# A change to a kernel

A Trainium2 kernel in raw Bass. Each change is traced through the code before it is run; then its result is given, and at the end why.

## The inputs

From the reference program:

~~~python
D_MODEL = 1024
BATCH = 1
SEQ = 1024
DEPTH = 1
DEC_BATCH = 1
DEC_SEQ = 512
PAST_LEN = 128
MIX_WIDTH = D_MODEL
HY_WIDTH = MIX_WIDTH // 2
ML_WIDTH = MIX_WIDTH - HY_WIDTH
ML_HEADS = 4
ML_HEAD_DIM = ML_WIDTH // ML_HEADS
ML_CHUNK = 64
HY_ORDER = 2
HY_EMB = 33
HY_BANDS = (HY_EMB - 1) // 2
HY_FILTER_HIDDEN = 64
HY_DECAY_TARGET = 1e-2
HY_FAST_DECAY_PCT = 0.3
HY_SLOW_DECAY_PCT = 1.5
HY_MAX_DECAY = math.log(HY_DECAY_TARGET) / HY_FAST_DECAY_PCT
HY_MIN_DECAY = math.log(HY_DECAY_TARGET) / HY_SLOW_DECAY_PCT
D_FF = 2816
EPS = 1e-6
OFF_Q = 3 * HY_WIDTH
OFF_K = OFF_Q + ML_WIDTH
OFF_V = OFF_K + ML_WIDTH
OFF_O = OFF_V + ML_WIDTH
OFF_G = OFF_O + ML_WIDTH
N_GATE = 4 * ML_HEADS
P_IN = OFF_G + N_GATE
CONV_CH = OFF_V
kernel_name = "hyena_mlstm_parallel_encoder"
F32 = jnp.float32
_drawn_inputs = setup_inputs
def setup_inputs(seed: int = 0) -> dict:
    key = jax.random.key(seed)
    ks = jax.random.split(key, 28)
    nrm = lambda k, shape, scale: jax.random.normal(k, shape, F32) * scale
    is_f = jnp.array([0.0, 1.0, 0.0, 1.0], F32)[None, :, None]
    gate_b = jnp.where(is_f > 0,
                       3.0 + 3.0 * jax.random.uniform(ks[5], (DEPTH, 4, ML_HEADS), F32),
                       0.1 * jax.random.normal(ks[6], (DEPTH, 4, ML_HEADS), F32)).reshape(DEPTH, N_GATE)
    return {
        "x_prompt": nrm(ks[0], (BATCH, SEQ, D_MODEL), 1.0),
        "x_sample": nrm(ks[1], (DEC_BATCH, DEC_SEQ, D_MODEL), 1.0),
        "norm1_g": 1.0 + nrm(ks[2], (DEPTH, D_MODEL), 0.02),
        "w_in": nrm(ks[3], (DEPTH, D_MODEL, P_IN), D_MODEL ** -0.5),
        "conv_w": nrm(ks[4], (DEPTH, 3, CONV_CH), 3 ** -0.5),
        "conv_b": nrm(ks[7], (DEPTH, CONV_CH), 0.02),
        "gate_b": gate_b,
        "filt_w1": nrm(ks[8], (DEPTH, HY_EMB, HY_FILTER_HIDDEN), HY_EMB ** -0.5),
        "filt_b1": nrm(ks[9], (DEPTH, HY_FILTER_HIDDEN), 0.1),
        "filt_freq1": 1.0 + nrm(ks[10], (DEPTH, HY_FILTER_HIDDEN), 0.1),
        "filt_w2": nrm(ks[11], (DEPTH, HY_FILTER_HIDDEN, HY_FILTER_HIDDEN), HY_FILTER_HIDDEN ** -0.5),
        "filt_b2": nrm(ks[12], (DEPTH, HY_FILTER_HIDDEN), 0.1),
        "filt_freq2": 1.0 + nrm(ks[13], (DEPTH, HY_FILTER_HIDDEN), 0.1),
        "filt_w3": nrm(ks[14], (DEPTH, HY_FILTER_HIDDEN, 2 * HY_ORDER * HY_WIDTH), HY_FILTER_HIDDEN ** -0.5),
        "hy_bias": nrm(ks[15], (DEPTH, HY_ORDER, HY_WIDTH), 0.1),
        "ml_norm_g": 1.0 + nrm(ks[16], (DEPTH, ML_WIDTH), 0.02),
        "w_out": nrm(ks[17], (DEPTH, MIX_WIDTH, D_MODEL), MIX_WIDTH ** -0.5),
        "norm2_g": 1.0 + nrm(ks[18], (DEPTH, D_MODEL), 0.02),
        "w_up": nrm(ks[19], (DEPTH, D_MODEL, 2 * D_FF), D_MODEL ** -0.5),
        "ffn_conv_w": nrm(ks[20], (DEPTH, 3, 2 * D_FF), 3 ** -0.5),
        "ffn_conv_b": nrm(ks[21], (DEPTH, 2 * D_FF), 0.02),
        "w_down": nrm(ks[22], (DEPTH, D_FF, D_MODEL), D_FF ** -0.5),
        "final_g": 1.0 + nrm(ks[23], (D_MODEL,), 0.02),
    }
def setup_inputs(seed=0):
    import zlib
    import numpy as np
    out = dict(_drawn_inputs(seed))
    spreads = {}
    factors = {'ml_norm_g': 8.0, 'norm2_g': 4.641, 'ffn_conv_b': 4.463, 'final_g': 2.894}
    for name, (base, spread) in spreads.items():
        noise = np.random.default_rng([zlib.crc32(name.encode()), seed]).standard_normal(out[name].shape)
        drawn = base * np.exp(spread * noise) if base else spread * noise
        out[name] = __import__('jax').numpy.asarray(drawn.astype(out[name].dtype))
    for name, factor in factors.items():
        out[name] = (out[name] * factor).astype(out[name].dtype)
    return out
~~~

## The kernel

This version passes the check below. Parts that the changes do not touch are left out, as marked.

~~~python
import math
from contextlib import ExitStack
import numpy as np
import concourse.bass as bass
from concourse import mybir
from concourse.alu_op_type import AluOpType as ALU
F32, F32R = mybir.dt.float32, mybir.dt.float32r
ACT = mybir.ActivationFunctionType
P = 128
D = 1024
KD = D // P
SEQS = [(0, 1024), (1024, 512)]
T = sum(n for _, n in SEQS)
TT = T // P
CH = 512
# ... lines 16 to 21 left out
KF = FF // P
EPS = 1e-6
CLASSES = 4
N_QK, N_MIX, N_V, N_O = 2 * HEADS, 3 * HY // P, HEADS, HEADS
# ... lines 26 to 31 left out
def pipelined(eng, kinds, stages, first=0, tail=True):
    count, deepest = len(kinds), max(lag for lag, _ in stages) if tail else 0
# ... lines 34 to 38 left out
        for lag, body in stages:
# ... lines 40 to 57 left out
class Phase:
# ... lines 59 to 63 left out
    def sb(self, name, shape, dt=F32):
        return self.ctx.enter_context(self.nc.sbuf_tensor(f"{self.name}_{name}", shape, dt))
    def ps(self, name, shape, dt=F32):
        return self.ctx.enter_context(self.nc.psum_tensor(f"{self.name}_{name}", shape, dt))
    def sem(self, name):
        self.sems.append(self.ctx.enter_context(self.nc.semaphore(f"{self.name}_{name}")))
        return self.sems[-1]
    def pool_dma_sem(self, name):
        return Phase.lasting.enter_context(self.nc.semaphore(f"{self.name}_{name}"))
# ... lines 73 to 84 left out
def three_pass(pe, out, w_hi, w_lo, x_hi, x_lo, first, last, joins=False):
# ... lines 86 to 88 left out
def norm_transpose(block, p, g, ident, ht_hi, ht_lo, bank, junk, x_dram=None, x_sb=None):
# ... lines 90 to 103 left out
    def _(sp):
        sp.dma_start(gain[:, :], g.rearrange("(a d) -> a d", a=1).broadcast_to([P, D])).then_inc(gain_loaded, 16)
        def load(k, b, turn, kind, before):
# ... lines 107 to 185 left out
    for _, n in SEQS:
# ... lines 187 to 198 left out
        self.eng, self.sem, self.count = eng, sem, 0
# ... lines 200 to 205 left out
HC = HY // 2
DIRS = 2
GATE_P = 64
SUB = 64
# ... lines 210 to 259 left out
def plan(streams, work, even=False):
    clock, done, order, at = {}, {}, [], [0] * len(streams)
# ... lines 262 to 275 left out
        start, rank, n, step, engine, time, delay = best
# ... lines 277 to 283 left out
    for _ in range(count):
        pe.transpose(out, ident[:, :], ident[:, :])
class Ahead:
    def __init__(self, nc, w):
        big = SEQS[0][1] // P
# ... lines 289 to 308 left out
        self.y_stored = [w.sem(f"y_stored{st}") for st in range(4)]
# ... lines 310 to 316 left out
def projections_filters_and_gates(nc, x_dram, g, w_tiles, conv_par, gate_bias, fwd, neg_t, rates, par, ident,
                                  qk_d, tok_d, o_d, gates_d, k_d, neg_max_d, fade_d, cols_d, ahead, outer_tab, inner_tab, masks, ml_gain):
    nts = [n // P for _, n in SEQS]
# ... lines 320 to 322 left out
    jobs = [(o, s, half) for o in range(ORDER) for s in range(len(SEQS)) for half in range(2)]
# ... lines 324 to 345 left out
    def work(step):
        kind, a = step[0], step[1:]
        if kind == "load_x":
            ring = 5 if a[0] < nts[0] else 2
            old = a[0] - ring
# ... lines 351 to 356 left out
        if kind == "turn_x":
            n = 2 * a[0] + a[1]
            old = ("low_x", (n - 3) // 2, (n - 3) % 2) if n < 2 * nts[0] else ("low_x", (n - 1) // 2, (n - 1) % 2)
# ... lines 360 to 385 left out
        if kind == "turn":
            at = t_uses.index(step)
            old = t_uses[at - 1]
# ... lines 389 to 418 left out
        if kind == "tap":
            old = [("root", a[0] - 1)] if a[1] == 0 else [("fade", a[0], a[1] - 1)]
# ... lines 421 to 513 left out
    turn_at, done_at, before, last_use = {}, {}, {}, None
    for step in order:
        kind, args = step[0], step[1:]
# ... lines 517 to 522 left out
        elif step in t_uses:
# ... lines 524 to 529 left out
    with ExitStack() as ctx:
# ... lines 531 to 545 left out
        ahead.stored = stored
        ahead.store_counts = {m: [16 * len(range(b, m, 2)) for b in range(2)] for m in (n0 + N_MIX + N_V + N_O + 1, len(tiles) - 1)}
        sem = {x: p.sem(x) for x in (
            "par_loaded const_set gain_loaded gain1_loaded squared_x rooted_x rstd_ready xn_ready turned_x high_x low_x w_high w_low multiplied centred half_step u_ready "
            "turned t_copied activated hid_loaded hid_done hid_step sined h2_loaded h2_high h2_low "
            "f_loaded w3_step w3_high w3_low tapped decay_ready decayed fixed squared added summed rooted biased step staged k_ready k_copied "
            "gates_loaded g_act g_dve soft own_ready past_ready m_ready a_ready top_ready exp_done col_turned col_copied g_stored").split()}
# ... lines 553 to 559 left out
            both = f.sb("both", [P, 2, nts[0], HC])
# ... lines 561 to 616 left out
        with nc.Block() as block:
            @block.sync
            def _(sp):
                def load_x(k):
                    buf, loaded, _ = x_of(k)
                    ring = 5 if k < nts[0] else 2
                    if k == nts[0]:
                        sp.dma_start(gain1[:, :], g.rearrange("(a d) -> a d", a=1).broadcast_to([P, D])).then_inc(sem["gain1_loaded"], 16)
                    if k % nts[0] >= ring or (k > nts[0] and k - nts[0] >= ring):
                        sp.wait_ge(sem["xn_ready"], k - ring + 1)
# ... lines 627 to 650 left out
                def store_k(c, ri, cls):
                    v = trans_at[c, ri, cls]
                    o, s, half = jobs[c]
                    s_n = sns[s]
                    sp.wait_ge(sem["k_copied"], v + 1)
                    for u2 in range(2):
                        sp.dma_start(k_d[s][o, cls * s_n:(cls + 1) * s_n, half, ri * SUB:(ri + 1) * SUB, u2, :].rearrange("k j e -> j k e"),
                                     kout[v % outs][u2 * SUB:(u2 + 1) * SUB, 0:s_n, :]).then_inc(k_stored[v % outs], 16)
# ... lines 659 to 674 left out
                def load_ahead(n):
                    if n == 0:
                        sp.wait_ge(sem["multiplied"], n0)
                        for s in range(len(SEQS)):
                            sp.dma_start(ahead.otab[s][:, :, :], outer_tab[s]).then_inc(ahead.otab_loaded, 16)
                        sp.dma_start(ahead.mask[:, :, :], masks).then_inc(ahead.const_loaded, 16)
                        sp.dma_start(ahead.gm[:, :], ml_gain).then_inc(ahead.const_loaded, 16)
                    elif n <= len(inner_tiles):
                        s, t = inner_tiles[n - 1]
                        sp.dma_start(ahead.tab[s][:, t, :, :, :], inner_tab[s][:, t]).then_inc(ahead.tab_loaded[s], 16)
                    elif n == z_from - 1:
                        sp.wait_ge(sem["exp_done"], 4)
                        sp.dma_start(fade_d, fade[:, :]).then_inc(sem["g_stored"], 16)
# ... lines 688 to 694 stand in the diff
                        for j in range(4):
                            sp.dma_start(ahead.cols[j][:, :, :, :], cols_d[j]).then_inc(ahead.const_loaded, 16)
                        for d in range(DIRS):
                            sp.dma_start(ahead.fade[:, d, :, :], fade_d[32 * d:32 * d + HEADS, :].rearrange("(a h) t -> a h t", a=1
                                         ).broadcast_to([P, HEADS, TT])).then_inc(ahead.const_loaded, 16)
                inner_tiles = [(s, t) for s in range(len(SEQS)) for t in range(len(spectral_classes(s)))]
                z_from = N_MIX + 4
# ... lines 702 to 728 left out
            def _(pool):
                def store(i):
                    s, k = tiles[i]
                    t0, n, nt = rows_cols(i)
                    kind, b, first = kind_of(i), i % 2, t0 // P
                    if kind in ("mix", "v"):
                        pool.wait_ge(sem["t_copied"], turn_at[i, nt // quad - 1] + 1)
# ... lines 736 to 759 left out
            def _(pe):
# ... lines 761 to 778 left out
                def product(i, c, kq):
# ... lines 780 to 798 left out
                    if ("product", i, c, kq) == last_product(i):
                        last.then_inc(sem["multiplied"], 1)
                def turn(i, q):
# ... lines 802 to 817 left out
                def tap(c, tt):
                    o, s, half = jobs[c]
# ... lines 820 to 837 left out
                def transform(c, ri, cls):
                    o, s, half = jobs[c]
# ... lines 840 to 866 left out
            def _(act):
                def square_x(k):
                    buf, loaded, turn = x_of(k)
# ... lines 870 to 886 left out
                        act.wait_ge(sem["multiplied"], i - 1)
# ... lines 888 to 892 left out
                    act.wait_ge(sem["multiplied"], i + 1)
# ... lines 894 to 928 left out
                def decay_of(c, tt):
                    o, s, half = jobs[c]
# ... lines 931 to 973 left out
            def _(dve):
                ch, hid, gch = Chain(dve, sem["step"]), Chain(dve, sem["hid_step"]), Chain(dve, sem["g_dve"])
# ... lines 976 to 994 left out
                def gather(i):
# ... lines 996 to 1007 left out
                    dve.wait_ge(sem["multiplied"], i + 1)
# ... lines 1009 to 1070 left out
                def add_bias(c):
                    o, s, half = jobs[c]
# ... lines 1073 to 1077 left out
                    dve.tensor_tensor(brow[:, :], root[0:1, :], bias[:, o, half * HC:(half + 1) * HC], ALU.mult).then_inc(sem["biased"], 1)
                    dve.wait_ge(sem["biased"], 2 * c + 1)
                    dve.wait_ge(sem["squared"], taps_before[c + 1])
                    dve.scalar_tensor_tensor(both[0:1, 0, 0, :], brow[:, :], 1.0 / SEQS[s][1], both[0:1, 0, 0, :],
                                             ALU.mult, ALU.add).then_inc(sem["biased"], 1)
# ... lines 1083 to 1123 left out
                def copy_k(c, ri, cls):
# ... lines 1125 to 1129 left out
                    dve.tensor_tensor(kout[v % outs][:, 0:s_n, :], cbank[:, 1 + v % 2, 0:s_n * HC].rearrange("p (k c) -> p k c", k=s_n),
                                      scale_row[c % 2][:, :, :].broadcast_to([P, s_n, HC]), ALU.mult).then_inc(sem["k_copied"], 1)
# ... lines 1132 to 1152 left out
                def maximum():
# ... lines 1154 to 1157 left out
                    dve.tensor_scalar(top[:, :], top[:, :], -1.0, None, ALU.mult).then_inc(sem["top_ready"], 1)
# ... lines 1159 to 1168 left out
                def past_weights():
                    low = tiled(top)
                    for rows, cols, back in scans():
                        c0, c1, edge = cols.start // P, cols.stop // P, 0 if back else P - 1
                        to, of = (slice(c0, c1 - 1), slice(c0 + 1, c1)) if back else (slice(c0 + 1, c1), slice(c0, c1 - 1))
                        dve.tensor_tensor(tiled(past)[rows, to, :], low[rows, to, :],
                                          low[rows, of, edge:edge + 1].broadcast_to([32, c1 - c0 - 1, P]), ALU.subtract)
                        last = dve.tensor_tensor(fade[rows, to], low[rows, to, edge], low[rows, of, edge], ALU.subtract)
                    last.then_inc(sem["past_ready"], 1)
                run({"scale_x": scale_x, "low_x": low_x, "low_w": low_w, "gather": gather, "argument": argument, "low_h2": low_h2,
                     "sum_w3": sum_w3, "low_w3": low_w3, "fade": decayed_tap, "add_bias": add_bias, "stage": stage, "copy_k": copy_k,
                     "forget": forget, "sum_f": sum_f, "input": input_gate, "top": running_top, "maximum": maximum,
                     "own": own_weights, "past": past_weights})
def long_convolutions_and_heads(nc, k_d, qk_d, tok_d, o_d, neg_max_d, ident, y_d, ahead, w_out):
# ... lines 1183 to 1194 stand in the diff
    quads_before = [t // quad for t in tiles_before]
    links_before = [t - j for j, t in enumerate(tiles_before)]
    def blocks(st):
        return range(nts[streams[st][0]])
    def carried(d, s, tt):
        return tt > 0 if d == 0 else tt < nts[s] - 1
    def outwards(s):
        nt = nts[s]
        return [x for i in range(nt // 2) for x in (nt // 2 - 1 - i, nt // 2 + i)]
# ... lines 1204 to 1217 stand in the diff
            if b < nb:
                conv.append(("join", 0.9, o, st, b))
            if b >= 2:
# ... lines 1221 to 1256 stand in the diff
    def keys_of(j):
        return [x for i in range(nts[jobs[j][1]] // quad)
                for x in [("weigh", 0.5, j, quad * i + t) for t in range(quad)] + [("keys", 1.4, j, i)]]
    def spread(one, other):
        out, at = [], 0
        for i, x in enumerate(one):
            out.append(x)
# ... lines 1264 to 1280 left out
    share = (sum(x[1] for x in heads) - gaps) / sum(x[1] for x in conv[leading:] if x[0] != "gap")
    schedule, credit, spent, at = [], 0.0, 0.0, 0
    for n, x in enumerate(conv):
        if x[0] == "gap":
            credit += x[1]
        else:
            schedule.append((x[0],) + x[2:])
            credit += share * x[1] if n >= leading else 0
        while at < len(heads) and spent < credit:
            schedule.append((heads[at][0],) + heads[at][2:])
# ... lines 1291 to 1302 stand in the diff
        return len(vy) % 8, vy[-8] if len(vy) >= 8 else None
    def take(bank, key, release):
        head_bank[bank, key], before[bank, key] = oldest()
        vy.append(release)
    for step in schedule:
        kind, args = step[0], step[1:]
        if kind == "split":
            v_at[args] = len(v_at)
            vy_of[step], before[args] = oldest()
            vy.append(("v_copied", len(v_at)))
# ... lines 1313 to 1340 left out
    with ExitStack() as ctx:
        p = Phase(nc, ctx, "mix")
        big = max(nts)
        p.sb("ahead", [P, ahead.size])
        z_slot, otab, tab, mask, gm, fade = ahead.z, ahead.otab, ahead.tab, ahead.mask, ahead.gm, ahead.fade
        a_cols, floor_cols, own_cols, past_cols = ahead.cols
        p.sb("sample", [P, 4 * big * HC])
        split_slot, class_slot = [None, ahead.split1], [None, ahead.classes1]
        kf = [p.sb(f"kf{b}", [P, 2, HC]) for b in range(ring)]
        og = p.sb("og", [P, T])
        gate_slot = [p.sb("gate0", [P, big, HC]), p.sb("gate1", [P, big // 2, HC])]
# ... lines 1352 to 1358 stand in the diff
        def split(st):
            i, b0 = slot(st)
            return split_slot[i][:, b0:b0 + len(blocks(st)), :, :]
        def classes(st):
            i, b0 = slot(st)
            return class_slot[i][:, 2 * b0:2 * (b0 + len(blocks(st))), :]
        prod = [p.sb(f"prod{b}", [P, 2, 2, HC]) for b in range(2)]
        q, k = (p.sb(x, [P, T]) for x in ("q", "k"))
        v = p.sb("v", [P, TT, W])
        e = [p.sb(f"e{d}", [P, TT, P]) for d in range(DIRS)]
        keys = [p.sb(f"keys{d}", [P, big, HD]) for d in range(DIRS)]
        state = p.sb("state", [P, big, DIRS, W])
# ... lines 1371 to 1381 stand in the diff
        z_loaded, y_stored, tab_loaded, head_stored = ahead.z_loaded, ahead.y_stored, ahead.tab_loaded, ahead.head_stored
        to_classes = [p.sem(f"to_classes{st}") for st in range(len(streams))]
        to_split = [[p.sem(f"to_split{st}_{b}") for b in blocks(st)] for st in range(len(streams))]
        k_loaded = [p.sem(f"k_loaded{b}") for b in range(ring)]
        gate_loaded = [p.sem(f"gate_loaded{b}") for b in range(2)]
        head_loaded, og_loaded = ([p.sem(f"{x}{s}") for s in range(len(SEQS))] for x in ("head_loaded", "og_loaded"))
# ... lines 1388 to 1396 stand in the diff
                    handlers[step[0]](*step[1:])
        with nc.Block() as block:
            @block.sync
            def _(sp):
                def load_k(g):
                    o, st, t = pairs[g]
                    s, half = streams[st]
                    sp.dma_start(kf[g % ring][:, :, :], k_d[s][o, t, half, :, :, :]).then_inc(k_loaded[g % ring], 16)
                def load_gate(o, st):
# ... lines 1406 to 1418 stand in the diff
                    if (o, b) == (1, 0):
# ... lines 1420 to 1426 stand in the diff
                    sp.wait_ge(sem["g_copied"], last_pair[o, st] + 1)
                    for b in blocks(st):
                        sp.dma_start(split(st)[:, b, :, :].rearrange("p h e -> p (h e)"),
                                     classes(st)[b::len(blocks(st)), :, :].rearrange("w (t h) e -> w t (h e)", h=2)
                                     ).then_inc(to_split[st][b], 16)
                def load_after(g):
                    if g + ring < len(pairs):
                        sp.wait_ge(sem["multiplied"], g + 1)
                        load_k(g + ring)
# ... lines 1436 to 1444 stand in the diff
                    first = t0 // P
                    if h:
                        sp.wait_ge(sem["attended"], DIRS * tiles_before[j - 1])
                    for d in range(DIRS):
                        sp.dma_start(e[d][:, first:first + nts[s], :].rearrange("p t q -> p (t q)"),
                                     neg_max_d[32 * d + h:32 * d + h + 1, t0:t0 + n].broadcast_to([P, n])).then_inc(head_loaded[s], 16)
                    sp.dma_start(k[:, t0:t0 + n], qk_d[HEADS + h, :, t0:t0 + n]).then_inc(head_loaded[s], 16)
                    sp.dma_start(q[:, t0:t0 + n], qk_d[h, :, t0:t0 + n]).then_inc(head_loaded[s], 16)
                    sp.dma_start(v[:, first:first + nts[s], 0:HD], tok_d[first:first + nts[s], :, 3 * HY + h * HD:3 * HY + (h + 1) * HD
                                                                        ].rearrange("t p c -> p t c")).then_inc(head_loaded[s], 16)
                def load_o(j):
                    h, s = jobs[j]
                    t0, n = SEQS[s]
                    if h:
                        sp.wait_ge(head_stored[s], 16 * h)
                    sp.dma_start(og[:, t0:t0 + n], o_d[h, :, t0:t0 + n]).then_inc(og_loaded[s], 16)
                def store_head(j):
                    h, s = jobs[j]
                    t0, n = SEQS[s]
                    sp.wait_ge(sem["scaled"], quads_before[j + 1])
# ... lines 1465 to 1476 stand in the diff
                        sp.dma_start(ahead.so_raw[b][:, :, :], y_d[:, :, t * P:(t + 1) * P].rearrange("k p t -> p k t")).then_inc(ahead.so_loaded[b], 16)
                def all_stored(m):
                    for b in range(2):
                        sp.wait_ge(ahead.stored[b], ahead.store_counts[m][b])
                    if m == max(ahead.store_counts):
                        sp.wait_ge(ahead.last_stored, 16)
                total_stored = max(ahead.store_counts)
                all_stored(total_stored)
                sp.wait_ge(sem["const_set"], 2)
                load_head(0)
                for step in schedule:
# ... lines 1488 to 1506 stand in the diff
                        gate_after(*args)
                    elif kind == "load_z":
                        load_z(*args)
                    elif kind == "load":
                        load_head(*args)
                    elif kind == "store_head":
                        store_head(*args)
                        if 0 < args[0] < len(jobs) - 1:
                            load_o(args[0] + 1)
                        if args[0] == len(jobs) - 2:
                            load_first_outputs()
            @block.gpsimd
            def _(pool):
                pool.memset(v[:, :, HD:W], 1.0).then_inc(sem["const_set"], 1)
                pool.memset(eps[:, :], EPS).then_inc(sem["const_set"], 1)
                pool.wait_ge(ahead.const_loaded, 128)
                def add_mask(j):
                    h, s = jobs[j]
                    first = SEQS[s][0] // P
                    pool.wait_ge(head_loaded[s], 80 * (h + 1))
                    for d in range(DIRS):
# ... lines 1528 to 1538 stand in the diff
                    if release:
                        pe.wait_ge(sem[release[0]], release[1])
                def split_tile(o, st, b):
                    s, _ = streams[st]
                    out = vyacc[vy_of["split", o, st, b]]
                    if o == 0:
                        pe.wait_ge(z_loaded[st], 16)
                    else:
                        pe.wait_ge(sem["z_ready"], y_at[0, st, b] + 1)
# ... lines 1548 to 1551 left out
                def forward(g):
                    o, st, t = pairs[g]
                    s, _ = streams[st]
                    if t == 0:
                        pe.wait_ge(tab_loaded[s], 16 * n_tiles[s])
# ... lines 1557 to 1562 left out
                def inverse(g):
                    o, st, t = pairs[g]
                    s, _ = streams[st]
                    pe.wait_ge(sem["multiplied"], g + 1)
# ... lines 1567 to 1573 left out
                def join_tile(o, st, b):
# ... lines 1575 to 1580 left out
                    last.then_inc(sem["y_ready"], 1)
                def turn_tile(st, b):
                    out = vyacc[vy_of["turn", st, b]]
                    pe.wait_ge(sem["z_ready"], y_at[1, st, b] + 1)
# ... lines 1585 to 1604 left out
                def link(j, i):
                    h, s = jobs[j]
                    nt, first, name = nts[s], SEQS[s][0] // P, "bc"[i % 2]
# ... lines 1608 to 1613 left out
                def attend(j, i):
                    h, s = jobs[j]
                    t0, first = SEQS[s][0], SEQS[s][0] // P
# ... lines 1617 to 1633 left out
                pe.wait_ge(ahead.otab_loaded, 16 * len(SEQS))
# ... lines 1635 to 1640 left out
            def _(act):
# ... lines 1642 to 1644 left out
                def copy_classes(g):
                    o, st, t = pairs[g]
                    act.wait_ge(sem["g_ready"], g + 1)
                    act.activation(classes(st)[:, 2 * t:2 * t + 2, :], vyacc[vy_of["inverse", g]][:, :, :], ACT.Copy).then_inc(sem["g_copied"], 1)
# ... lines 1649 to 1651 left out
                def copy_turned(st, b):
                    act.wait_ge(sem["transposed"], t_at[st, b] + 1)
                    if b == 0:
                        for back in to_split[st]:
                            act.wait_ge(back, 16 * ORDER)
                    for x in range(HC // P):
                        last = act.activation(turned(st)[:, x, :, b], vyacc[vy_of["turn", st, b]][:, 0, x * P:(x + 1) * P], ACT.Copy)
                    last.then_inc(sem["copied"], 1)
                def store_turned(st):
                    s, half = streams[st]
                    t0, n = SEQS[s]
                    act.wait_ge(sem["copied"], t_at[st, len(blocks(st)) - 1] + 1)
                    for x in range(HC // P):
                        act.dma_start(y_d[half * (HC // P) + x, :, t0:t0 + n], turned(st)[:, x, :, :].rearrange(
                            "p t b -> p (t b)")).then_inc(y_stored[st], 16)
                def weigh_tile(j, tt):
                    h, s = jobs[j]
                    tile = SEQS[s][0] // P + tt
                    if (j, tt) == (0, 0):
                        act.wait_ge(sem["const_set"], 2)
                        act.wait_ge(ahead.const_loaded, 128)
                    if tt == 0:
                        act.wait_ge(sem["diag_ready"], DIRS * (j + 1))
# ... lines 1675 to 1677 left out
                def scale_keys(j, i):
                    h, s = jobs[j]
                    first = SEQS[s][0] // P
# ... lines 1681 to 1688 left out
                def age(j, i):
                    h, s = jobs[j]
                    first, tt = SEQS[s][0] // P, outwards(s)[i]
                    for d, name in ((0, "a"), (1, "c")):
                        if carried(d, s, tt):
                            act.wait_ge(sem["attended"], DIRS * (tiles_before[j] + i) + d + 1)
                            act.activation(state[:, tt, d, :], bank(name, "attend", j, i)[:, 0:W], ACT.Copy,
                                           scale=past_cols[:, first + tt, d, h:h + 1]).then_inc(sem["aged"], 1)
                def magnitude(j):
                    nt = nts[jobs[j][1]]
                    act.wait_ge(sem["combined"], DIRS * tiles_before[j + 1])
# ... lines 1700 to 1704 left out
                run({"split": copy_split, "inverse": copy_classes, "turn": copy_turned, "store": store_turned,
                     "weigh": weigh_tile, "keys": scale_keys, "attend": age, "magnitude": magnitude, "root": root})
            @block.vector
            def _(dve):
                ch = Chain(dve, sem["norm_step"])
                def multiply(g):
                    dve.wait_ge(k_loaded[g % ring], 16 * (g // ring + 1))
                    dve.wait_ge(sem["x_ready"], g + 1)
                    if g >= 2:
# ... lines 1714 to 1722 stand in the diff
                        dve.wait_ge(gate_loaded[i], 16 * (n + 1))
                    dve.wait_ge(sem["y_ready"], y_at[o, st, b] + 1)
                    dve.tensor_tensor(z(st)[:, b, :], vyacc[vy_of["join", o, st, b]][:, 0, :], gate_slot[i][:, b, :],
                                      ALU.mult).then_inc(sem["z_ready"], 1)
                def weigh(j, i):
# ... lines 1728 to 1730 left out
                    if (j, i) == (0, 0):
                        dve.wait_ge(ahead.const_loaded, 128)
# ... lines 1733 to 1738 left out
                def add_state(j, i):
                    h, s = jobs[j]
                    nt, first = nts[s], SEQS[s][0] // P
# ... lines 1742 to 1755 left out
                def combine(j, i):
                    h, s = jobs[j]
                    first, tt = SEQS[s][0] // P, outwards(s)[i]
                    n = tiles_before[j] + i
                    for d, name in ((0, "a"), (1, "c")):
                        dve.wait_ge(sem["attended"], DIRS * n + d + 1)
# ... lines 1762 to 1768 left out
                def shares(j):
                    h, s = jobs[j]
                    nt, first = nts[s], SEQS[s][0] // P
# ... lines 1772 to 1776 left out
                def weight(j, d):
                    nt = nts[jobs[j][1]]
                    if d == 0:
                        dve.wait_ge(sem["combined"], DIRS * tiles_before[j + 1])
# ... lines 1781 to 1792 left out
                def unit(j):
# ... lines 1794 to 1796 left out
                    dve.tensor_tensor(part_of(j, 0), part_of(j, 0), rs[:, 0:nt].unsqueeze(2).broadcast_to([P, nt, HD]),
                                      ALU.mult).then_inc(sem["normed"], 1)
                def scale(j, i):
# ... lines 1800 to 1805 left out
                    dve.scalar_tensor_tensor(og[:, cs], bank("b", "turn_head", j, i), gm[:, h:h + 1], og[:, cs],
                                             ALU.mult, ALU.mult).then_inc(sem["scaled"], 1)
# ... lines 1808 to 1815 left out
CHAINS = {"p1": (0, True), "p2": (0, False), "p6": (1, True), "p7": (1, False), "p4": (1, False), "p5": (2, True), "p3": (2, False)}
# ... lines 1817 to 1819 left out
def output_and_mlp(nc, ahead, y_d, x_dram, g, w_tiles, conv_par, ident, s_d, w_quads, t_d, x_d, final_g, outs):
    half, KQ = D // 2, KF // 2
    n_slots, n_raw, n_rows, n_own = 22, 6, 3, 2
    n_tiles, pieces = 2 * KF, KD // 2
    KH = KD // 2
    big, small = (n for _, n in SEQS)
# ... lines 1826 to 1842 left out
    def work(step):
        kind, a = step[0], step[1:]
# ... lines 1845 to 1919 left out
        if kind == "high_a":
# ... lines 1921 to 1923 left out
            first = {"a11": [("low_w", n_tiles - 2)], "a12": [("low_w", n_tiles - 1)], "s23": [("product", n_tiles - 2, pieces - 1)]}.get(q, [last_small])
# ... lines 1925 to 2072 left out
    with ExitStack() as ctx:
# ... lines 2074 to 2079 left out
        sem = {x: p.sem(x) for x in names}
# ... lines 2081 to 2089 left out
        y_stored = [p.pool_dma_sem(f"y_stored{b}") for b in range(2)]
# ... lines 2091 to 2221 left out
        with nc.Block() as block:
# ... lines 2223 to 2263 left out
                        sp.wait_ge(sem["multiplied"], n_tiles)
# ... lines 2265 to 2287 left out
                        sp.wait_ge(sem["multiplied"], n_tiles)
# ... lines 2289 to 2326 left out
            def _(pool):
# ... lines 2328 to 2336 left out
                def sum_s(m, n):
                    first, second = ([g[:, h * CH:(h + 1) * CH] for g in gt] for h in range(2))
# ... lines 2339 to 2384 left out
                    pool.wait_ge(sem["y_ready"], f + 1)
# ... lines 2386 to 2423 left out
                        act.wait_ge(sem["multiplied"], i - 1)
# ... lines 2425 to 2429 left out
                    act.wait_ge(sem["multiplied"], i + 1)
# ... lines 2431 to 2455 left out
                        act.wait_ge(sem["multiplied"], n_tiles)
                    elif q == "s23":
                        act.wait_ge(sem["multiplied"], n_tiles - 1)
# ... lines 2459 to 2469 left out
                            act.wait_ge(sem["multiplied"], n_tiles)
# ... lines 2471 to 2702 left out
                    dve.scalar_tensor_tensor(y[f % 2][:, :], side_of(f), y_rstd[:, f:f + 1], y_gain[:, :], ALU.mult, ALU.mult).then_inc(sem["y_ready"], 1)
# ... lines 2704 to 2708 left out
            def _(pe):
# ... lines 2710 to 2740 left out
                        last.then_inc(sem["multiplied"], 1)
                def turn_q(j, q):
# ... lines 2743 to 2748 left out
                    k, first = ns + 2 * j + (q in ("b12", "b22")), KH if q in ("b21", "b22") else 0
# ... lines 2750 to 2753 left out
                def prod(k, x):
                    q, at, other = OPERANDS[x]
                    first = CHAINS[x][1]
# ... lines 2757 to 2791 left out
def encoder(nc, a, out_prompt, out_sample):
# ... lines 2793 to 2806 left out
    with ExitStack() as whole:
# ... lines 2808 to 2816 left out
        ahead = Ahead(nc, w)
# ... lines 2818 to 2823 left out
def laid_out(inputs):
    get = {n: np.asarray(v) for n, v in inputs.items()}
# ... lines 2826 to 2845 left out
    def pairs(m):
# ... lines 2847 to 2875 left out
~~~

## The check

Each version is built for the chip and then run in the instruction-level simulator with its race detector on. The run must end, and the outputs must be finite and agree with the reference within bounds. A version can fail by a data race, a semaphore race, a deadlock, NaN or inf, wrong values, a read of memory that it has not written, or a refusal by the build. The simulator fills memory that was never written with NaN and refuses most reads of bytes that still belong to an earlier tile.

## Change 1, to the kernel above

~~~diff
--- before.py
+++ after.py
@@ -688,7 +688,7 @@
                         for b in range(2):
                             sp.wait_ge(stored[b], 16 * len(range(b, n0 + 1 + N_MIX, 2)))
                     elif z_from <= n < z_from + 3:
-                        st, s, half, z = ((0, 0, 0, ahead.z[0]), (2, 1, 0, ahead.z[1][:, 0:nts[1], :]), (3, 1, 1, ahead.z[1][:, nts[1]:, :]))[n - z_from]
+                        st, s, half, z = ((0, 0, 0, ahead.z[1]), (2, 1, 0, ahead.z[0][:, 0:nts[1], :]), (3, 1, 1, ahead.z[0][:, nts[1]:, :]))[n - z_from]
                         sp.dma_start(z[:, :, :], token_rows(tok_d, s, 2 * HY + half * HC, HC)).then_inc(ahead.z_loaded[st], 16)
                     elif n == z_from + 3:
                         sp.wait_ge(sem["g_stored"], 96)
@@ -1183,12 +1183,18 @@
     streams = [(s, half) for s in range(len(SEQS)) for half in range(2)]
     nts = [n // P for _, n in SEQS]
     n_tiles = [len(spectral_classes(s)) for s in range(len(SEQS))]
-    turns = [(0, 0), (0, 2), (0, 3), (1, 0), (1, 2), (1, 3), (0, 1), (1, 1)]
-    pairs = [(o, st, t) for o, st in turns for t in range(n_tiles[streams[st][0]])]
+    turns = [(0, 2), (0, 3), (0, 0), (1, 2), (1, 3), (0, 1), (1, 0), (1, 1)]
+    n_pairs = [n_tiles[s] for s, _ in streams]
+    early = n_pairs[0] // 2
+    runs = [(0, 2, 0, n_pairs[2]), (0, 3, 0, n_pairs[3]), (0, 0, 0, n_pairs[0]), (1, 2, 0, n_pairs[2]), (1, 3, 0, n_pairs[3]),
+            (1, 0, 0, early), (0, 1, 0, n_pairs[1]), (1, 0, early, n_pairs[0]), (1, 1, 0, n_pairs[1])]
+    pairs = [(o, st, t) for o, st, first, end in runs for t in range(first, end)]
     last_pair = {(o, st): max(g for g, pair in enumerate(pairs) if pair[:2] == (o, st)) for o, st in turns}
     first_pair = {(o, st): min(g for g, pair in enumerate(pairs) if pair[:2] == (o, st)) for o, st in turns}
+    sharers = {0: [x for x in turns if x[1] < 2], 1: [x for x in turns if x[1] >= 2]}
     lag, ring = 2, 3
-    turn_at = {(0, 0): 12, (0, 2): 16, (0, 3): 20, (1, 0): 28, (1, 2): 32, (1, 3): 36}
+    turn_at = {(0, 2): 8, (0, 3): 12, (0, 0): 20, (1, 2): 24}
+    load_at = {2: ("load_gate", 0, 2), 3: ("load", 1), 4: ("load_o", 0), 8: ("load_gate", 0, 0), 10: ("load_o", 1)}
     jobs = [(h, s) for h in range(HEADS) for s in (1, 0)]
     quad, W = 4, HD + 1
     tiles_before = [sum(nts[s] for _, s in jobs[:j]) for j in range(len(jobs) + 1)]
@@ -1204,14 +1210,21 @@
     conv = []
     def split_all(o, st):
         conv.extend([("split", 0.9, o, st, b) for b in blocks(st)])
-    def pair_step(g, count):
-        if g - lag >= 0 and (g - lag) < len(pairs):
-            conv.append(("inverse", 1.8, g - lag))
-            for o, st in turns:
-                if last_pair[o, st] == g - lag:
-                    conv.append(("back", 0, o, st))
-        if g < count:
+    def inverse_of(g):
+        conv.append(("inverse", 1.8, g))
+        for o, st in turns:
+            if last_pair[o, st] == g:
+                conv.append(("back", 0, o, st))
+    def pair_steps(first, end):
+        for g in range(first, end):
+            if g - lag >= first:
+                inverse_of(g - lag)
             conv.append(("forward", 0.9, g))
+            for turn in turns:
+                if turn_at.get(turn) == g:
+                    join_all(*turn)
+        for g in range(end - lag, end):
+            inverse_of(g)
     def join_all(o, st):
         nb = len(blocks(st))
         for b in range(nb + 2):
@@ -1221,36 +1234,21 @@
                 conv.append(("split", 0.9, 1, st, b - 2) if o == 0 else ("turn", 0.3, st, b - 2))
         if o == 1:
             conv.append(("store", 0, st))
-    for st in (0, 2, 3):
+    for st in (2, 3, 0):
         split_all(0, st)
     leading = len(conv)
     conv.append(("gap", 3.2))
-    alone = first_pair[0, 1]
-    for g in range(alone):
-        pair_step(g, alone)
-        for turn in turns:
-            if turn_at.get(turn) == g:
-                join_all(*turn)
-                if turn == (1, 0):
-                    conv.append(("load_z", 0, 1))
-    conv.append(("gap", 3))
+    pair_steps(0, first_pair[0, 1])
+    join_all(1, 3)
+    conv.append(("load_z", 0, 1))
+    conv.append(("gap", 6))
     split_all(0, 1)
+    conv.append(("gap", 8))
+    pair_steps(first_pair[0, 1], first_pair[1, 1])
+    join_all(0, 1)
+    join_all(1, 0)
     conv.append(("gap", 5))
-    for g in range(alone, first_pair[1, 1] + lag):
-        pair_step(g, first_pair[1, 1])
-        for turn in turns:
-            if turn_at.get(turn) == g:
-                join_all(*turn)
-    conv.append(("gap", 9))
-    join_all(0, 1)
-    conv.append(("gap", 9))
-    for g in range(first_pair[1, 1], len(pairs)):
-        if g >= first_pair[1, 1] + lag:
-            pair_step(g, len(pairs))
-        else:
-            conv.append(("forward", 0.9, g))
-    for g in range(len(pairs), len(pairs) + lag):
-        pair_step(g, len(pairs))
+    pair_steps(first_pair[1, 1], len(pairs))
     conv.append(("gap", 9))
     join_all(1, 1)
     heads = []
@@ -1291,12 +1289,6 @@
             spent += heads[at][1]
             at += 1
     schedule += [(x[0],) + x[2:] for x in heads[at:]]
-    for n, step in enumerate(schedule):
-        if step[0] == "load":
-            near = [m for m in range(n, min(n + 12, len(schedule))) if schedule[m][0] == "back"]
-            if near:
-                schedule.insert(near[-1], schedule.pop(n))
-                break
     v_at, y_at, t_at, vy = {}, {}, {}, []
     before, vy_of, head_bank = {}, {}, {}
     def oldest():
@@ -1352,7 +1344,7 @@
         class_slot[0] = p.sb("classes0", [P, 2 * big, HC])
         split_slot[0] = p.sb("split0", [P, big, 2, HC])
         def slot(st):
-            return (0, 0) if st < 2 else (1, (st - 2) * big // 2)
+            return (1, 0) if st == 0 else (0, 0 if st == 1 else (st - 2) * big // 2)
         def z(st):
             i, b0 = slot(st)
             return z_slot[i][:, b0:b0 + len(blocks(st)), :]
@@ -1371,11 +1363,12 @@
         den, rden = p.sb("den", [P, big, DIRS]), p.sb("rden", [P, big, DIRS])
         ss, rs = p.sb("ss", [P, big]), p.sb("rs", [P, big])
         eps = p.sb("eps", [P, 1])
+        kf_turned = [p.sb(f"kf_turned{b}", [P, 2, HC]) for b in range(ring)]
         vyacc = [p.ps(f"vyacc{b}", [P, 2, HC]) for b in range(8)]
         def bank(x, *step):
             return vyacc[head_bank[x, step]][:, :, :].rearrange("p a c -> p (a c)")
         names = ("v_ready v_copied x_ready multiplied g_ready g_copied "
-                 "y_ready z_ready transposed copied "
+                 "y_ready z_ready transposed copied k_exchanged "
                  "const_set diag_ready scored k_turned k_copied exp_ready weighted linked stated attended aged combined "
                  "abs_ready norm_step squared rooted_head normed turned scaled").split()
         sem = {x: p.sem(x) for x in names}
@@ -1388,9 +1381,8 @@
         def cols(half):
             return slice(half * HC, (half + 1) * HC)
         def gate_of(o, st):
-            i = slot(st)[0]
-            same = [x for x in turns if slot(x[1])[0] == i]
-            return i, same.index((o, st))
+            i = 0 if st < 2 else 1
+            return i, sharers[i].index((o, st))
         def run(handlers):
             for step in schedule:
                 if step[0] in handlers:
@@ -1406,13 +1398,13 @@
                     s, half = streams[st]
                     i, n = gate_of(o, st)
                     if n:
-                        earlier = [x for x in turns if slot(x[1])[0] == i][n - 1]
+                        earlier = sharers[i][n - 1]
                         sp.wait_ge(sem["z_ready"], y_at[earlier + (len(blocks(earlier[1])) - 1,)] + 1)
                     sp.dma_start(gate_slot[i][:, 0:nts[s], :], token_rows(tok_d, s, o * HY + half * HC, HC)).then_inc(gate_loaded[i], 16)
                 def load_z(st):
                     s, half = streams[st]
-                    if st == 1:
-                        sp.wait_ge(sem["transposed"], t_at[0, len(blocks(0)) - 1] + 1)
+                    for old in (2, 3):
+                        sp.wait_ge(sem["transposed"], t_at[old, len(blocks(old)) - 1] + 1)
                     sp.dma_start(z(st), token_rows(tok_d, s, 2 * HY + half * HC, HC)).then_inc(z_loaded[st], 16)
                 def shuffle_classes(o, st, b):
                     sp.wait_ge(sem["v_copied"], v_at[o, st, b] + 1)
@@ -1420,7 +1412,8 @@
                         for back in to_split[st]:
                             sp.wait_ge(back, 16)
                     if (o, st, b) == (0, 1, 0):
-                        sp.wait_ge(y_stored[0], 16 * (HC // P))
+                        for old in (2, 3):
+                            sp.wait_ge(y_stored[old], 16 * (HC // P))
                     sp.dma_start(classes(st)[b::len(blocks(st)), :, :].rearrange("w (t h) e -> w t (h e)", h=2),
                                  split(st)[:, b, :, :].rearrange("p h e -> p (h e)")).then_inc(to_classes[st], 16)
                 def shuffle_split(o, st):
@@ -1436,9 +1429,8 @@
                 def gate_after(o, st, b):
                     if b == len(blocks(st)) - 1:
                         i, n = gate_of(o, st)
-                        same = [x for x in turns if slot(x[1])[0] == i]
-                        if n + 1 < len(same):
-                            load_gate(*same[n + 1])
+                        if n + 1 < len(sharers[i]):
+                            load_gate(*sharers[i][n + 1])
                 def load_head(j):
                     h, s = jobs[j]
                     t0, n = SEQS[s]
@@ -1465,12 +1457,11 @@
                     sp.dma_start(y_d[HY // P + h, :, t0:t0 + n], og[:, t0:t0 + n]).then_inc(head_stored[s], 16)
                 def load_out_weights(n):
                     if n == 0:
-                        for st in (2, 3):
-                            sp.wait_ge(y_stored[st], 16 * (HC // P))
+                        sp.wait_ge(y_stored[0], 16 * (HC // P))
                     sp.dma_start(ahead.wo_raw[:, n, :, :], w_out[n // (KD // 2), n % (KD // 2), :, :, :]).then_inc(ahead.wo_loaded[n], 16)
                 def load_first_outputs():
                     sp.wait_ge(head_stored[1], 16 * HEADS)
-                    for st in (2, 3):
+                    for st in (2, 3, 0):
                         sp.wait_ge(y_stored[st], 16 * (HC // P))
                     for b in range(2):
                         t = SEQS[1][0] // P + b
@@ -1488,19 +1479,17 @@
                     kind, args = step[0], step[1:]
                     if kind == "split":
                         shuffle_classes(*args)
-                        if args == (0, 0, nts[0] - 1):
+                        if args == (0, 2, nts[1] - 1):
                             for g in range(ring):
                                 load_k(g)
-                        if args == (0, 3, nts[1] - 1):
-                            load_head(1)
-                            load_gate(0, 0)
-                            load_o(0)
-                            load_gate(0, 2)
-                            load_o(1)
                     elif kind == "forward":
                         load_after(*args)
-                        if pairs[args[0]][:2] == (1, 1):
-                            load_out_weights(pairs[args[0]][2])
+                        if args[0] in load_at:
+                            kind, *of = load_at[args[0]]
+                            {"load": load_head, "load_gate": load_gate, "load_o": load_o}[kind](*of)
+                        first = args[0] - len(pairs) + n_pairs[1] - 2
+                        for n in [first] * (0 <= first) + [KD - 2, KD - 1] * (first == KD - 3):
+                            load_out_weights(n)
                     elif kind == "back":
                         shuffle_split(*args)
                     elif kind == "join":
@@ -1528,11 +1517,29 @@
                         part = e[d][:, first:first + nts[s], :]
                         pool.tensor_tensor(part, part, mask[:, d:d + 1, :].broadcast_to([P, nts[s], P]),
                                            ALU.add).then_inc(sem["diag_ready"], 1)
+                def exchange(g):
+                    pool.wait_ge(k_loaded[g % ring], 16 * (g // ring + 1))
+                    if g >= ring:
+                        pool.wait_ge(sem["multiplied"], g - ring + 1)
+                    if masked:
+                        pool.wait_ge(sem["diag_ready"], DIRS * masked)
+                    if g:
+                        pool.wait_ge(sem["k_exchanged"], 2 * g)
+                    pool.tensor_copy(kf_turned[g % ring][0:SUB, :, :], kf[g % ring][SUB:P, :, :]).then_inc(sem["k_exchanged"], 1)
+                    pool.wait_ge(sem["k_exchanged"], 2 * g + 1)
+                    pool.tensor_copy(kf_turned[g % ring][SUB:P, :, :], kf[g % ring][0:SUB, :, :]).then_inc(sem["k_exchanged"], 1)
                 add_mask(0)
-                add_mask(1)
+                masked, exchanged = 1, ring
+                for g in range(ring):
+                    exchange(g)
                 for step in schedule:
-                    if step[0] == "load":
-                        add_mask(*step[1:])
+                    if step[0] == "forward" and step[1] + ring < len(pairs):
+                        exchange(step[1] + ring)
+                        exchanged = step[1] + ring + 1
+                    elif step[0] == "attend" and step[2] == 0 and step[1] + 1 < len(jobs):
+                        pool.wait_ge(sem["k_exchanged"], 2 * exchanged)
+                        add_mask(step[1] + 1)
+                        masked = step[1] + 2
             @block.tensor
             def _(pe):
                 def free(release):
@@ -1714,9 +1721,8 @@
                         dve.wait_ge(sem["g_ready"], g - 1)
                     x, kk = vyacc[vy_of["forward", g]], kf[g % ring]
                     dve.tensor_tensor(prod[g % 2][:, :, 0, :], x[:, :, :], kk[:, :, :], ALU.mult)
-                    dve.tensor_tensor(prod[g % 2][0:SUB, :, 1, :], x[0:SUB, :, :], kk[SUB:P, :, :], ALU.mult)
-                    dve.tensor_tensor(prod[g % 2][SUB:P, :, 1, :], x[SUB:P, :, :], kk[0:SUB, :, :],
-                                      ALU.mult).then_inc(sem["multiplied"], 1)
+                    dve.wait_ge(sem["k_exchanged"], 2 * (g + 1))
+                    dve.tensor_tensor(prod[g % 2][:, :, 1, :], x[:, :, :], kf_turned[g % ring][:, :, :], ALU.mult).then_inc(sem["multiplied"], 1)
                 def finish(o, st, b):
                     i, n = gate_of(o, st)
                     if b == 0:
~~~

### Trace

1. Hunks in order.
 - Earlier phase: the early z loads swap `ahead.z[0]` and `ahead.z[1]`.
 - Turn order: `turns`, `runs`, `pairs`, `sharers`, `turn_at` and `load_at` are new, and (1,0) is cut into two runs.
 - Conv list: `pair_steps` and `inverse_of` replace `pair_step`; the joins, `load_z` and gaps move; the block that moved a "load" next to a "back" goes.
 - `slot`: st 0 now has slot 1; sts 1, 2 and 3 share slot 0.
 - New `kf_turned` ring (three [P,2,256] fp32) and semaphore `k_exchanged`.
 - Gates use `sharers`; waits in `load_z`, `shuffle_classes`, `load_out_weights` and `load_first_outputs` change.
 - SP triggers: first loads come from `load_at`, and output weights start two pairs into (1,1).
 - Pool: `exchange` is added, and `add_mask(j+1)` moves to attend(j,0).
 - DVE: two half-partition products become one over 128 partitions.

2. Pair numbers. Classes are [P, 2*big, HC] with two entries per pair, which gives 8 and 4 pairs per turn. `runs` gives (0,2) 0-3, (0,3) 4-7, (0,0) 8-15, (1,2) 16-19, (1,3) 20-23, (1,0) 24-27, (0,1) 28-35, (1,0) 36-39, (1,1) 40-47: 48 pairs, each once. So `first_pair[0,1]` = 28 and `first_pair[1,1]` = 40.

3. Is every back before its join, and every split before its forward? With lag 2, `last_pair[0,2]` = 3 is inverted at g=5 and joined at 8. (0,3): 7, 9, 12. (0,0): 15, 17, 20. (1,2): 19, 21, 24. (1,3): 23 is inverted at 25 and joined after pair 27. The second splits come inside the first joins: (1,2) at 8 before 16, (1,3) at 12 before 20, (1,0) at 20 before 24, (1,1) after 39 before 40. `pair_steps(28, 40)` flushes 38 and 39, so back(1,0) precedes `join_all(1, 0)`. Consistent.

4. Slot shapes. The old st 2 and 3 filled eight blocks of slot 1, so eight for st 0 fit there. Slot 0 holds st 2 at 0 and st 3 at 4, and later st 1 at 0-7. The swapped early loads match `z(st)`: st 0 in `z[1]`, st 2 in `z[0][:, 0:4]`, st 3 in the rest. The split run of (1,0) leaves results in slot 1 while (0,1) uses slot 0, so the interleaving does not share classes.

5. Is st 1 written over sts 2 and 3 too early? `load_z(1)` waits for `sem["transposed"]` past the last turn of both, which is the last reader of their z. The PE split of (0,1) follows join(1,3) in PE order, and the skill's PSUM page says matmuls complete in program order; ACT's copy into split slot 0 follows the PE split it copies. Classes slot 0 is written after `sp.wait_ge(y_stored[old], 16 * (HC // P))`, 32 for each of 2 and 3, and those stores follow `act.wait_ge(back, 16 * ORDER)`. Ordered.

6. Gates. `sharers[0]` is (0,0),(0,1),(1,0),(1,1) and `sharers[1]` is (0,2),(0,3),(1,2),(1,3); the joins run in these orders. First loads sit at forwards 8 and 2, before joins at 20 and 8. Later ones come from `gate_after` and wait for the earlier turn's last `z_ready`. Loaded count 16*(n+1) agrees with `finish`.

7. Output weights. `first` = g - 42: g=42 gives 0, and g=47 gives 5 plus 6 and 7, so all eight once. "sample" is 4*8*256 elements, exactly the split and classes of slot 1. The wait is now `y_stored[0]`; st 0 is that slot's only owner, and its store follows its turn, join and backs. `load_first_outputs` waits for 2 and 3 (the y_d it reads) and also 0.

8. Exchange, first trips. Who writes `kf_turned`? `exchange(g)` copies 64:128 to 0:64 and back, both in SBUF fp32, legal for GpSimd; all 128 partitions are covered. After g=0 the semaphore is 2; DVE's multiply(0) waits for 2*(0+1) = 2. The second copy waits for 2g+1, so the two increments are ordered. At g=3 the pool waits for `multiplied` 1, so slot 0 has been read; at g=47, for 45. `kf` is reloaded with g+3 after `multiplied` g+1, and that multiply waited for both copies, so the pool's reads have ended. No race here. The product operands are PSUM x and SBUF `kf_turned`: one PSUM tensor input, as the skill's PSUM page allows.

9. Can the pool's queue close a cycle? exchange(g+3) follows forward g, and multiply(g+3) needs it; SP's load_k(g+3) waits only for multiply(g). Closed for the convolution alone. Now attend(0,0): the pool stops in `add_mask(1)` until load_head(1), which SP issues after `load_after(3)`, needing `multiplied` 4. That needs exchange(3), done at forward 0. So the pool may stop straight after forward 0 and SP still arrives. The leading credit of 3.2 is used by four weighs and one keys step (3.4), so attend(0,0) does not precede forward 0 if job 0's keys lead the list; the list itself is left out.

10. Later jobs: `load_head(j+1)` waits for attends through job j-1, and the pool asks for it at attend(j,0). A cycle would need load(j+1) several forwards after attend(j,0), or weigh(j+1,0) several forwards ahead of it. The heads list deciding this is left out. ACT's weigh waits for `diag_ready` 2*(j+2), which the pool supplies without waiting for ACT directly; the count agrees with jobs masked in order. Open, but nothing printed shows a cycle.

11. `load_first_outputs` at store_head(6) now waits for st 0's store. SP must by then have done back(1,0) and the (1,0) gate. By printed weights these lie near three quarters of conv, while job 7 alone is 8 of 48 head tiles, so store_head(6) should come later. `load_o(0)` and (1) sit at forwards 4 and 10, early for their jobs.

12. Space: `kf_turned` adds 3 * 2 KiB = 6 KiB per partition; the total cannot be formed from printed lines.

13. Weighing. Buffer moves, gate order, reuse waits and exchange counts all close. The riskiest new access is DVE's read of `kf_turned`, closed by `dve.wait_ge(sem["k_exchanged"], 2 * (g + 1))` and, for reuse, by the pool's wait on `multiplied`. What remains is a possible queue cycle around the moved masks, and the 6 KiB. A pass is forecast.

Verdict before the run: it passes the check (chance of passing: 71 in 100).

### Result

The version passed the check. It also gave the right result on a Trainium2 chip.

## Why change 1 passed

A near version failed with a data race:

~~~text
RaceCondition: Serialization hazard (Pool instruction with Q7 core 4 reading SBUF partitions 64-79 then Pool instruction with Q7 core 0 reading SBUF partitions 64-79): the earlier instruction is Pool instruction #116 and engine Pool is only synchronized with Pool instructions through #114 when the current instruction issues; two Q7 cores both reading, or both writing, the same 16 SBUF partitions at the same time can corrupt data and hang the Pool engine (seen on trn2 hardware). Make the Pool engine wait for the earlier instruction's completion before it issues the current one.
Earlier instruction:
[cut]
~~~

From that version to this one:

~~~diff
--- before.py
+++ after.py
@@ -1522,7 +1522,13 @@
                     if g >= ring:
                         pool.wait_ge(sem["multiplied"], g - ring + 1)
-                    pool.tensor_copy(kf_turned[g % ring][0:SUB, :, :], kf[g % ring][SUB:P, :, :])
+                    if masked:
+                        pool.wait_ge(sem["diag_ready"], DIRS * masked)
+                    if g:
+                        pool.wait_ge(sem["k_exchanged"], 2 * g)
+                    pool.tensor_copy(kf_turned[g % ring][0:SUB, :, :], kf[g % ring][SUB:P, :, :]).then_inc(sem["k_exchanged"], 1)
+                    pool.wait_ge(sem["k_exchanged"], 2 * g + 1)
                     pool.tensor_copy(kf_turned[g % ring][SUB:P, :, :], kf[g % ring][0:SUB, :, :]).then_inc(sem["k_exchanged"], 1)
                 add_mask(0)
+                masked, exchanged = 1, ring
                 for g in range(ring):
                     exchange(g)
@@ -1530,6 +1536,9 @@
                     if step[0] == "forward" and step[1] + ring < len(pairs):
                         exchange(step[1] + ring)
+                        exchanged = step[1] + ring + 1
                     elif step[0] == "attend" and step[2] == 0 and step[1] + 1 < len(jobs):
+                        pool.wait_ge(sem["k_exchanged"], 2 * exchanged)
                         add_mask(step[1] + 1)
+                        masked = step[1] + 2
             @block.tensor
             def _(pe):
@@ -1713,5 +1722,5 @@
                     x, kk = vyacc[vy_of["forward", g]], kf[g % ring]
                     dve.tensor_tensor(prod[g % 2][:, :, 0, :], x[:, :, :], kk[:, :, :], ALU.mult)
-                    dve.wait_ge(sem["k_exchanged"], g + 1)
+                    dve.wait_ge(sem["k_exchanged"], 2 * (g + 1))
                     dve.tensor_tensor(prod[g % 2][:, :, 1, :], x[:, :, :], kf_turned[g % ring][:, :, :], ALU.mult).then_inc(sem["multiplied"], 1)
                 def finish(o, st, b):
~~~

The easiest break is on the Pool queue, between `add_mask` and `exchange`. The settled rule is that Q7 cores are counted from the start partition of the operand. The mask addition covers 128 partitions from 0, so its core 4 reads 64-79. The copy from `kf[g % ring][SUB:P, :, :]` starts at 64, so its core 0 reads 64-79. The Trainium skill's GPSIMD page says consecutive Pool instructions are not a barrier between cores. The message adds that two cores both reading the same 16 partitions at the same time can corrupt data and hang the engine; it speaks of partitions, and here the mask addition and the copy read different buffers.

The near version put no completion wait between them. Its message, core 4 and then core 0 on 64-79, names a mask addition followed by the first copy: in this Pool block a copy of 64 partitions uses only cores 0 to 3, so only a mask addition reads with core 4, and only the first copy reads 64-79 with core 0.

Here `pool.wait_ge(sem["diag_ready"], DIRS * masked)` holds the copy until every mask so far is done: 2 after `add_mask(0)`. The other directions close too. `2 * g + 1` separates the two copies, `2 * g` separates one exchange from the next, and `2 * exchanged` precedes a later mask. Since each exchange now increments twice, DVE waits for `2 * (g + 1)`. The version passed the check and gave the right result on a Trainium2 chip.

The trace in hindsight. Step 8 decided most of the forecast: its counts of 2, 2g+1 and `multiplied` 45 at g=47 recount correctly. It closed the reuse of `kf` and `kf_turned`, but took the 2g+1 wait only as ordering increments. No step asked which Q7 core touches which partitions. The wait on `DIRS * masked`, which prevents the near version's race, and the wait on `2 * exchanged`, which guards the opposite order, were never traced, so the riskiest place was misplaced at the DVE read. Steps 9 and 10 rested on the left-out head list, and step 11 on an estimate of timing. The result settles those cycle doubts and the 6 KiB of step 12.

To carry over. When a change adds Pool copies that start at partition 64 among Pool instructions that start at 0, map each operand's cores from its start partition and look for a completion wait at every such neighbouring pair, in both orders, even where the buffers differ.
